# A change to a kernel

A Trainium2 kernel in raw Bass for eight cores. Each change is traced through the code before it is run; then its result is given, and at the end why.

## The inputs

From the reference program:

~~~python
D_MODEL = 1024
BATCH = 16
SEQ = 256
DEPTH = 2
DEC_BATCH = 8
DEC_SEQ = 2048
PAST_LEN = 256
EPS = 1e-6
NEG_INF = -1e30
GRID_W = 64
N_A_LAYERS = (DEPTH + 1) // 2
N_C_LAYERS = DEPTH // 2
H_A = 4
DK_A = 128
DV_A = 128
A_KEY = H_A * DK_A
A_WIDTH = H_A * DV_A
HGRN_CHUNK = 32
H_B = 8
DH_B = 64
B_WIDTH = H_B * DH_B
NA_KH = 8
NA_KW = 16
NA_COL_BLOCK = 16
NA_BAND = NA_COL_BLOCK + NA_KW
NA_N_COL_BLOCKS = GRID_W // NA_COL_BLOCK
CTX_Q_BLOCK = 128
EVEN_SPLITS = (A_KEY, A_KEY, A_KEY, A_WIDTH, A_WIDTH, B_WIDTH, B_WIDTH, B_WIDTH, B_WIDTH)
EVEN_IN = 3 * A_KEY + 2 * A_WIDTH + 4 * B_WIDTH
W_C = 1024
H_C = 8
BW_C = W_C // H_C
CONV_W = 4
RG_C = 8.0
def setup_inputs(seed: int = 0) -> dict:
    key = jax.random.key(seed)
    ks = jax.random.split(key, 24)
    def nrm(k, shape, s):
        return jax.random.normal(k, shape, jnp.float32) * s
    x_prompt = nrm(ks[0], (BATCH, SEQ, D_MODEL), 1.0)
    x_sample = nrm(ks[1], (DEC_BATCH, DEC_SEQ, D_MODEL), 1.0)
    state_hgrn = nrm(ks[2], (DEC_BATCH, N_A_LAYERS, 2, H_A, DK_A, DV_A), 0.5)
    cache_na_k = nrm(ks[3], (DEC_BATCH, N_A_LAYERS, H_B, PAST_LEN, DH_B), 1.0)
    cache_na_v = nrm(ks[4], (DEC_BATCH, N_A_LAYERS, H_B, PAST_LEN, DH_B), 1.0)
    state_rglru = nrm(ks[5], (DEC_BATCH, N_C_LAYERS, 2, W_C), 0.5)
    c = nrm(ks[6], (DEC_BATCH, D_MODEL), 1.0)
    c_ctx = nrm(ks[7], (D_MODEL,), 1.0)
    norm_gain = 1.0 + nrm(ks[8], (DEPTH, D_MODEL), 0.02)
    w_mod = nrm(ks[9], (DEPTH, D_MODEL, 3 * D_MODEL), D_MODEL ** -0.5)
    b_mod = nrm(ks[10], (DEPTH, 3 * D_MODEL), 0.02)
    w_in_even = nrm(ks[11], (N_A_LAYERS, D_MODEL, EVEN_IN), D_MODEL ** -0.5)
    w_out_even = nrm(ks[12], (N_A_LAYERS, A_WIDTH + B_WIDTH, D_MODEL), (A_WIDTH + B_WIDTH) ** -0.5)
    hgrn_lb_logits = nrm(ks[13], (2, N_A_LAYERS + 1, A_KEY), 0.5)
    hgrn_out_gain = 1.0 + nrm(ks[14], (N_A_LAYERS, H_A, DV_A), 0.02)
    na_rel_bias = nrm(ks[15], (N_A_LAYERS, H_B, 2 * NA_KH - 1, 2 * NA_KW - 1), 0.1)
    w_in_odd = nrm(ks[16], (N_C_LAYERS, D_MODEL, 2 * W_C), D_MODEL ** -0.5)
    w_out_odd = nrm(ks[17], (N_C_LAYERS, W_C, D_MODEL), W_C ** -0.5)
    conv_w = nrm(ks[18], (N_C_LAYERS, CONV_W, W_C), CONV_W ** -0.5)
    conv_b = nrm(ks[19], (N_C_LAYERS, W_C), 0.02)
    rg_gate_w = nrm(ks[20], (N_C_LAYERS, 2, 2, H_C, BW_C, BW_C), BW_C ** -0.5)
    rg_gate_b = nrm(ks[21], (N_C_LAYERS, 2, 2, W_C), 0.02)
    a_pow = jax.random.uniform(ks[22], (N_C_LAYERS, 2, W_C), jnp.float32, 0.9, 0.999)
    a_base = a_pow ** (1.0 / RG_C)
    rg_lambda = jnp.log(a_base) - jnp.log1p(-a_base)
    final_gain = 1.0 + nrm(ks[23], (D_MODEL,), 0.02)
    return {'x_prompt': x_prompt, 'x_sample': x_sample, 'state_hgrn': state_hgrn,
            'cache_na_k': cache_na_k, 'cache_na_v': cache_na_v, 'state_rglru': state_rglru,
            'c': c, 'c_ctx': c_ctx, 'norm_gain': norm_gain, 'w_mod': w_mod, 'b_mod': b_mod,
            'w_in_even': w_in_even, 'w_out_even': w_out_even, 'hgrn_lb_logits': hgrn_lb_logits,
            'hgrn_out_gain': hgrn_out_gain, 'na_rel_bias': na_rel_bias,
            'w_in_odd': w_in_odd, 'w_out_odd': w_out_odd, 'conv_w': conv_w, 'conv_b': conv_b,
            'rg_gate_w': rg_gate_w, 'rg_gate_b': rg_gate_b, 'rg_lambda': rg_lambda,
            'final_gain': final_gain}
~~~

## The kernel

This version passes the check below. Parts that the changes do not touch are left out, as marked.

~~~python
import numpy as np
import concourse.bass as bass
import concourse.mybir as mybir
from concourse.bass_utils import run_bass_kernel_spmd
F32 = mybir.dt.float32
BF16 = mybir.dt.bfloat16
AF = mybir.ActivationFunctionType
ALU = mybir.AluOpType
EPS = 1e-6
class Sig:
    def __init__(self, nc, name, book, whole):
        self.sem = nc.alloc_semaphore(name=name)
# ... lines 13 to 15 left out
    def up(self, key, by=1):
        self.n += by
        self.book[key] = self.n
        return self.sem, by
    def at(self, key):
        return self.sem, self.book[key] if self.whole else 1
# ... lines 22 to 31 left out
    def wait_ge(self, sem, value):
        k = id(sem)
        if self.seen.get(k, 0) < value:
            self.e.wait_ge(sem, value)
            self.seen[k] = value
# ... lines 37 to 42 left out
    def f32(self, n):
        n = (n + 1) // 2 * 2
        assert self.off + n <= self.n, (self.name, self.off, n, self.n)
        v = self.t[:, self.off:self.off + n]
        self.off += n
        return v
    def bf16(self, n):
        m = (n + 3) // 4 * 2
        assert self.off + m <= self.n, (self.name, self.off, m, self.n)
        v = self.t[:, self.off:self.off + m].bitcast(BF16)
        self.off += m
        return v[:, 0:n]
    def reset(self):
        self.off = 0
V_COND, V_NG, V_BMOD, V_LBL, V_OG, V_CW, V_CB, V_GB, V_LAM, V_SRG, NV = 0, 16, 32, 80, 96, 100, 132, 140, 172, 188, 204
SEQS = [(0, 2048, 0, [(0, 2048, -1)]), (2048, 512, 1, [(0, 256, 0), (256, 256, 1)])]
BANDS = [0, 8, 24, 32]
def build_once(book, whole):
    nc = bass.Bass("TRN2", target_bir_lowering=False)
    sg = Signals(nc, book, whole)
    def din(name, shape):
        return nc.dram_tensor(name, list(shape), F32, kind="ExternalInput").ap()
    def dout(name, shape):
        return nc.dram_tensor(name, list(shape), F32, kind="ExternalOutput").ap()
# ... lines 67 to 71 left out
    rows = din("rows", [128, 3072])
# ... lines 73 to 76 left out
    w_out_e = din("w_out_e", [1024, 1024])
    w_in_o = din("w_in_o", [1024, 2048])
    w_out_o = din("w_out_o", [1024, 1024])
# ... lines 80 to 84 left out
    o_rg = dout("o_rg", [2, 2, 1024])
    xres = nc.dram_tensor("xres", [2560, 1024], F32, kind="Internal").ap()
    gscr = nc.dram_tensor("gscr", [2, 128, 2048], F32, kind="Internal").ap()
    psum = nc.alloc_psum_tensor("psum", [128, 4096], F32).ap()
    banks = [psum[:, 512 * i:512 * (i + 1)] for i in range(8)]
    PA = Arena(nc, "persist", 25700)
    LA = Arena(nc, "phase", 27400)
# ... lines 92 to 96 left out
    ident_f, ones_f, masks = cst[:, 0:128], cst[:, 128:256], cst[:, 256:512].rearrange("p (d t) -> p d t", d=2)
    ident_b = PA.bf16(128)
# ... lines 99 to 111 left out
    rgfin = PA.f32(32).rearrange("p (s d c) -> p s d c", s=2, d=2)
# ... lines 113 to 123 left out
    plan = [("pre",)]
# ... lines 125 to 131 left out
    for hp in range(4):
# ... lines 133 to 146 left out
    def lay(ph):
        LA.reset()
        L = NS()
# ... lines 150 to 162 left out
        if kind == "hgrn":
# ... lines 164 to 173 left out
            L.N = [[LA.f32(128) for _ in range(9)] for _ in range(2)]
# ... lines 175 to 178 left out
            L.gs = [LA.bf16(512) for _ in range(5)]
            L.sq = LA.f32(512)
            L.rs = [LA.f32(512) for _ in range(2)]
            L.t1 = LA.f32(512)
            L.AB = [[LA.f32(64).rearrange("p (a n) -> p a n", a=2) for _ in range(2)] for _ in range(2)]
# ... lines 184 to 195 stand in the diff
            L.KcT = [LA.bf16(256) for _ in range(2)]
            L.Vc = [LA.bf16(512).rearrange("p (c h m) -> p c h m", c=2, h=2) for _ in range(2)]
            L.rd = LA.f32(512)
# ... lines 199 to 216 stand in the diff
    lays = [lay(ph) for ph in plan]
    def hg_units(h):
        return [(1, h, 0), (0, h, 1), (0, h, 0)]
# ... lines 220 to 233 left out
    def hg_place(si, d, n):
        N = 32 if si == 0 else 8
# ... lines 236 to 319 left out
    AT_KINDS = [("P", 0)] + [k for b in range(4) for k in (("C", b), ("R", 2 * b), ("R", 2 * b + 1))]
    AT_STEPS = [(hp, *k) for hp in range(4) for k in AT_KINDS]
    def at_step(hp, *k):
        return 13 * hp + AT_KINDS.index(k)
    def at_block(n):
        hp, kind, i = AT_STEPS[n]
        return 5 * hp + (0 if kind == "P" else 1 + (i if kind == "C" else i // 2))
    def at_first(n):
        return AT_STEPS[n][1] != "R"
    def at_last(n):
        return AT_STEPS[n][1] == "P" or (AT_STEPS[n][1] == "R" and AT_STEPS[n][2] % 2 == 1)
# ... lines 331 to 333 left out
        return list(range(max(a - 1, 0), min(a + 1, 7) + 1))
    def at_bias(a):
        return [(0, 256, 256), (256, 768, 256)] if a == 0 else [(0, 1024, 256), (256, 256, 256)] if a == 7 else [(0, 0, 768)]
# ... lines 337 to 357 stand in the diff
    AT_X = at_extra()
    at_turns = [x for n in range(-1, 52) for half in AT_X[n] for x in half]
    at_turn = {x: i for i, x in enumerate(at_turns)}
    at_vt = [x for x in at_turns if x[0] == "T"]
    def at_vtbuf(L, hp, b):
        return L.VT[at_vt.index(("T", hp, b)) % 2]
    def at_xbank(x):
        return banks[6 + at_turn[x] % 2]
    def at_taken(x):
        return sg["at_taken_act" if x[0] in ("G", "N", "T") else "at_taken_dve"].at(x)
# ... lines 368 to 376 left out
    def at_o(hh, a, j):
        return grid(banks[4 + hh])[:, 4 * (a % 2):4 * (a % 2) + 4, 16 * j:16 * j + 16]
    def rg_turn(c, d, b, gt):
        return 25 * c + (10 * d + 2 * b + gt if gt is not None else 20 + b)
    def rg_s(L, c, d):
        return L.a[(2 * c + 2) % 3] if d == 0 else L.u[(c + 1) % 2][1]
# ... lines 383 to 386 left out
        return 0 if i < 16 else 1
    def out_x(L, i):
# ... lines 389 to 394 stand in the diff
        def mm8(out, w, c0, n, rhs_of, last):
            for k in range(8):
                ins = pe.matmul(out, lhsT=w[:, k, c0:c0 + n], rhs=rhs_of(k), start=k == 0, stop=k == 7)
            ins.then_inc(*last)
        def turn_tile(p, i, L):
            q.wait_ge(*sg["xn"].at((p, i)))
            if i >= 4 and i % 4 == 0:
# ... lines 402 to 408 stand in the diff
                w = L.wm[cb % 2]
                q.wait_ge(*sg["silub"].at(0))
                q.wait_ge(*sg["wm_dve"].at((l, cb)))
                q.wait_ge(*sg["wm_act"].at((l, cb)))
                if cb < 4:
                    for jj in range(4):
# ... lines 415 to 417 left out
                        for k in range(8):
                            ins = pe.matmul(banks[2 + j % 2][:, 0:2], lhsT=w[:, k, jj * 128:(jj + 1) * 128], rhs=L.silub[:, k, :], start=k == 0, stop=k == 7)
                        ins.then_inc(*sg["mod_mm"].up((l, j)))
                else:
                    q.wait_ge(*sg["screp"].at(0))
                    for c in range(2):
                        if (l, cb) > (0, 4):
                            q.wait_ge(*sg["gate_bc"].at((l, 4, c) if cb == 5 else (0, 5, c)))
                        for k in range(8):
                            ins = pe.matmul(banks[c], lhsT=L.screp[:, k, c, :], rhs=w[:, k, :], start=k == 0, stop=k == 7)
# ... lines 428 to 436 left out
        def hgrn(p, L):
# ... lines 438 to 444 left out
            def V(i):
# ... lines 446 to 453 left out
            def G(si, h, b):
                wait_w(q, ("hg", h))
                mm8(turn("G", si, h, b), wslot["hg", h], 384, 128, lambda k: hTs[si][:, k, 512 * b:512 * (b + 1)], sg["hg_gmm"].up((si, h, b)))
            def Q(u, b):
# ... lines 458 to 526 left out
        def attn(p, L):
# ... lines 528 to 558 left out
            def S(n):
                hp, kind, i = AT_STEPS[n]
                QT, KT = L.QT[hp % 2], L.KT[hp % 2]
# ... lines 562 to 582 left out
                else:
                    for ci, ch in enumerate(at_chunks(i)):
                        q.wait_ge(*sg["at_taken_dve"].at(("K", hp, ch // 2)))
                        for j in range(4):
                            for hh in range(2):
# ... lines 588 to 591 left out
                                if ch == at_chunks(i)[-1] and j == 3:
                                    ins.then_inc(*sg["at_s"].up((n, hh)))
            def PV(n):
# ... lines 595 to 598 left out
                elif kind == "P":
                    q.wait_ge(*sg["at_taken_dve"].at(("V", hp, 4)))
                else:
                    for ch in at_chunks(i):
                        q.wait_ge(*sg["at_taken_dve"].at(("V", hp, ch // 2)))
                for hh in range(2):
# ... lines 605 to 611 left out
                    elif kind == "P":
                        for seg in range(2):
                            for c in range(2):
                                ins = pe.matmul(banks[4 + hh][:, 256 * seg:256 * (seg + 1)], lhsT=L.Vp[:, 2 * seg + c, hh, :], rhs=P[:, 512 * seg + 256 * c:512 * seg + 256 * (c + 1)], start=c == 0, stop=c == 1)
# ... lines 616 to 623 left out
            for n in range(52):
# ... lines 625 to 627 left out
                if n >= 1:
                    PV(n - 1)
                for x in AT_X[n][1]:
# ... lines 631 to 636 stand in the diff
                    if i >= 2:
                        q.wait_ge(*sg["out_res"].at((p, i - 2, half)))
                    for k in range(8):
                        q.wait_ge(*sg["woutg"].at((p, c, k)))
                        ins = pe.matmul(banks[2 * (i % 2) + half], lhsT=yT_all[:, k, 128 * i:128 * (i + 1)], rhs=L.woutg[c][:, k, 512 * half:512 * (half + 1)], start=k == 0, stop=k == 7)
# ... lines 642 to 647 left out
        def rg(p, L):
# ... lines 649 to 661 left out
            def gates(c, d, b):
                q.wait_ge(*sg["rg_xcb"].at((c, b // 4)))
# ... lines 664 to 682 left out
        for p, ph in enumerate(plan):
# ... lines 684 to 686 left out
    def act_program(act):
# ... lines 688 to 718 left out
        def hgrn(p, L):
# ... lines 720 to 734 left out
            def LN(u, d):
# ... lines 736 to 744 left out
                act.activation(out=dst, in_=halves(L.th[d][:, 0:64 * n], n), func=AF.Ln, scale=nhoml[:, d, u[1]:u[1] + 1],
                               bias=fbias[:, d, u[1]:u[1] + 1]).then_inc(*sg["hg_ln"].up((u, d)))
# ... lines 747 to 764 left out
            def MC(si, h, d, g):
                if d == 1 and h >= 1:
                    q.wait_ge(*sg["hg_o"].at((si, h - 1, g, 1)))
                for n in hg_blocks(d, g):
                    j = hg_place(si, d, n)
                    link = hg_link(si, h, d, j)
                    if not hg_starts(si, j):
                        if j == 0:
                            q.wait_ge(*sg["hg_Sx"].at((h, d)))
                            src = L.Sx[d]
                        else:
                            q.wait_ge(*sg["hg_N"].at((si, h, d, j - 1)))
                            src = hg_state(L, d, link - 1)
# ... lines 778 to 814 left out
        def attn(p, L):
            def X(x):
# ... lines 817 to 835 left out
                elif x[0] == "N":
# ... lines 837 to 839 left out
                    q.wait_ge(*sg["at_x"].at(x))
                    act.activation(out=L.stage[n % 2], in_=at_xbank(x), func=AF.Copy).then_inc(*sg["at_taken_act"].up(x))
            def E(n, hh):
# ... lines 843 to 845 left out
                if kind == "R":
                    w = 256 * len(at_chunks(i))
                    q.wait_ge(*sg["at_add"].at((n, hh)))
                    act.activation(out=L.P[hh][n % 2][:, 0:w], in_=L.sb[hh][:, 0:w], func=AF.Exp).then_inc(*sg["at_p"].up((n, hh)))
                else:
                    q.wait_ge(*sg["at_s"].at((n, hh)))
                    act.activation(out=L.P[hh][n % 2], in_=psum[:, 1024 * hh:1024 * (hh + 1)], func=AF.Exp).then_inc(*sg["at_p"].up((n, hh)))
            def D(n):
# ... lines 854 to 857 left out
                for hh in range(2):
                    q.wait_ge(*sg["at_pv"].at((n, hh)))
                    act.activation(out=rd[64 * hh:64 * hh + 64, :], in_=banks[4 + hh][64 - 64 * hh:128 - 64 * hh, :], func=AF.Ln).then_inc(*sg["at_ln"].up((m, hh)))
# ... lines 861 to 864 left out
            for n in range(52):
# ... lines 866 to 870 left out
                    D(n - 1)
                for x in AT_X[n][1]:
# ... lines 873 to 878 stand in the diff
                if l == 0 and i >= 5 and i % 4 == 1:
                    turned(p, 1, i // 4 - 1)
            if l == 0:
                turned(p, 1, 4)
        def rg(p, L):
            def tap(c):
                xc = L.xc[c % 2]
                for s_, cols in ((0, slice(0, 2048)), (1, slice(2048, 2560))):
                    for b in (range(4) if s_ == 0 else (4,)):
                        q.wait_ge(*sg["rg_xmm"].at((c, b)))
                    if c >= 2:
                        q.wait_ge(*sg["rg_v"].at((c - 2, 1)))
                        q.wait_ge(*sg["rg_xcb"].at((c - 2, s_)))
                    act.activation(out=xc[:, cols], in_=psum[:, cols], func=AF.Identity, scale=cw[:, 2, c:c + 1],
                                   bias=vt[:, V_CB + c:V_CB + c + 1]).then_inc(*sg["rg_tap"].up((c, s_)))
            def tanh(c, d):
                a, u = L.a[(2 * c + d) % 3], L.u[c % 2][d]
                if 2 * c + d >= 3:
                    before = 2 * c + d - 3
                    q.wait_ge(*sg["rg_scan"].at((before // 2, before % 2)))
                if c >= 1:
                    q.wait_ge(*sg["rg_mul"].at((c - 1, d)))
                if c >= 2 and d == 0:
                    q.wait_ge(*sg["rg_y"].at(c - 2))
                for b in range(5):
                    for gt, dst in ((0, a), (1, u)):
                        q.wait_ge(*sg["rg_gtmm"].at((c, d, b, gt)))
                        act.activation(out=dst[:, RG_BLOCKS[b]], in_=banks[5 + rg_turn(c, d, b, gt) % 3], func=AF.Tanh, scale=0.5,
                                       bias=gbh[:, d, gt, c:c + 1]).then_inc(*sg["rg_taken"].up((c, d, b, gt)))
            def silu(c, b):
                if b == 0 and c >= 1:
                    q.wait_ge(*sg["rg_y"].at(c - 1))
                q.wait_ge(*sg["rg_gmm"].at((c, b)))
                act.activation(out=L.gs[:, RG_BLOCKS[b]], in_=banks[5 + rg_turn(c, 0, b, None) % 3], func=AF.Silu).then_inc(*sg["rg_taken"].up((c, 0, b, None)))
            def decay(c):
                for d in range(2):
                    a = L.a[(2 * c + d) % 3]
                    q.wait_ge(*sg["rg_taken"].at((c, d, 4, 1)))
                    act.activation(out=a, in_=a, func=AF.Exp, scale=cc4[:, d, c:c + 1], bias=cc4[:, d, c:c + 1]).then_inc(*sg["rg_a"].up((c, d)))
                for d in range(2):
                    q.wait_ge(*sg["rg_a"].at((c, d)))
                    if c >= 1:
                        q.wait_ge(*(sg["rg_scan"].at((c - 1, 1)) if d == 0 else sg["rg_sum"].at(c - 1)))
                    act.activation(out=rg_s(L, c, d), in_=L.a[(2 * c + d) % 3], func=AF.Square).then_inc(*sg["rg_a2"].up((c, d)))
                for d in range(2):
                    s_ = rg_s(L, c, d)
# ... lines 925 to 945 left out
        act.activation(out=cc1, in_=cc1, func=AF.Ln, bias=1.0).then_inc(*sg["cc_sp"].up(0))
        for p, ph in enumerate(plan):
# ... lines 948 to 950 left out
    def dve_program(dve):
        q = Once(dve)
        def tt(out, in0, in1, op):
            return dve.tensor_tensor(out=out, in0=in0, in1=in1, op=op)
        def ts(out, in0, s1, op0, s2=None, op1=None):
            if op1 is None:
                return dve.tensor_scalar(out=out, in0=in0, scalar1=s1, scalar2=None, op0=op0)
            return dve.tensor_scalar(out=out, in0=in0, scalar1=s1, scalar2=s2, op0=op0, op1=op1)
        def stt(out, in0, s, in1, op0, op1):
            return dve.scalar_tensor_tensor(out=out, in0=in0, scalar=s, in1=in1, op0=op0, op1=op1)
        def scan(out, d0, d1, initial):
            return dve.tensor_tensor_scan(out=out, data0=d0, data1=d1, initial=initial, op0=ALU.mult, op1=ALU.add)
        def turned(p, l, g):
            q.wait_ge(*sg["xnT"].at((p, 4 * g + 3)))
            q.wait_ge(*sg["Amod"].at(l))
            c = out_cond(4 * g)
            for k in range(4, 8):
                ins = ts(hT_all[:, k, 512 * g:512 * (g + 1)], out_turned(k), Amod[:, l, c, k:k + 1], ALU.mult, s2=fm[:, l, k, c:c + 1], op1=ALU.add)
            ins.then_inc(*sg["hT_dve"].up((p, g)))
        def scale_rows(p, i, xt, L):
            ssq, rstd = L.stats[:, 2 * i:2 * i + 1], L.stats[:, 2 * i + 1:2 * i + 2]
# ... lines 972 to 980 stand in the diff
                if n >= 2:
                    l0, cb0 = PRE_W[n - 2][1:]
                    q.wait_ge(*(sg["mod_mm"].at((l0, 4 * cb0 + 3)) if cb0 < 4 else sg["gate_mm"].at((l0, cb0, 1))))
                q.wait_ge(*sg[f"wraw{2 * (n % 2)}"].at((p, n)))
                dve.tensor_copy(out=L.wm[cb % 2][:, 0:4, :], in_=L.raw[2 * (n % 2)]).then_inc(*sg["wm_dve"].up((l, cb)))
            def take(l, cb):
                if cb < 4:
                    for j in range(4 * cb, 4 * cb + 4):
                        q.wait_ge(*sg["mod_mm"].at((l, j)))
                        ts(fm[:, l, j, :], banks[2 + j % 2][:, 0:2], bmod[:, l, j:j + 1], ALU.add).then_inc(*sg["fm"].up((l, j)))
                    if cb == 3:
                        q.wait_ge(*sg["fm"].at((l, 15)))
                        for c in range(2):
                            ins = stt(Amod[:, l, c, :], fm[:, l, 8:16, c], 1.0, ngain[:, l, :], ALU.add, ALU.mult)
# ... lines 995 to 997 left out
                if l == 1:
                    q.wait_ge(*sg["gscr"].at(0))
                for c in range(2):
                    q.wait_ge(*sg["gate_mm"].at((l, cb, c)))
                    n0 = (cb - 4) * 512
                    tt(L.gate_bc[:, c, n0:n0 + 512], banks[c], L.rowt[:, 1024 * l + n0:1024 * l + n0 + 512], ALU.add).then_inc(*sg["gate_bc"].up((l, cb, c)))
# ... lines 1004 to 1029 left out
        def hgrn(p, L):
# ... lines 1031 to 1038 left out
            def K(u, d):
# ... lines 1040 to 1110 left out
            def CH(si, h, d, g):
                m = hg_nth["KV", si, h, d, g]
                q.wait_ge(*sg["hg_kv"].at((m, "all")))
                for n in hg_blocks(d, g):
# ... lines 1115 to 1122 left out
                    else:
                        if j == 0:
                            q.wait_ge(*sg["hg_Sx"].at((h, d)))
                            src = L.Sx[d]
                        else:
                            q.wait_ge(*sg["hg_N"].at((si, h, d, j - 1)))
                            src = hg_state(L, d, link - 1)
# ... lines 1130 to 1154 left out
        def attn(p, L):
            def X(x):
                bk = at_xbank(x)
                if x[0] in ("Q", "K"):
# ... lines 1159 to 1164 left out
                    else:
                        KT = L.KT[hp % 2][:, 1024 * b:]
# ... lines 1167 to 1200 left out
            def Y(n):
# ... lines 1202 to 1204 left out
                if m >= 1:
                    q.wait_ge(*sg["at_y"].at(m - 1))
                for hh in range(2):
                    hs = slice(64 * hh, 64 * hh + 64)
                    tt(num[hs, :], banks[4 + hh][hs, :], L.rd[hs, :], ALU.mult).then_inc(*sg["at_num"].up((m, hh)))
                q.wait_ge(*sg["at_num"].at((m, 1)))
                q.wait_ge(*sg["at_taken_act"].at(("G", hp, 4 if m % 5 == 0 else m % 5 - 1)))
                tt(yT_all[:, 4 + hp, at_cols(m)], num, L.gs[hp % 2][:, at_cols(m)], ALU.mult).then_inc(*sg["at_y"].up(m))
# ... lines 1213 to 1224 left out
        def out(p, l, L):
            def add(i):
                q.wait_ge(*sg[f"xin{i // 2 % 3}"].at((p, i // 2)))
                xt = out_x(L, i)
                for half in range(2):
                    hsl = slice(512 * half, 512 * (half + 1))
                    q.wait_ge(*sg["out_mm"].at((p, i, half)))
                    tt(xt[:, hsl], banks[2 * (i % 2) + half], xt[:, hsl], ALU.add).then_inc(*sg["out_res"].up((p, i, half)))
            def final(i):
                xt = out_x(L, i)
                ssq, rstd = L.stats[:, 2 * i:2 * i + 1], L.stats[:, 2 * i + 1:2 * i + 2]
                q.wait_ge(*sg["rms"].at((p, i)))
                dve.reciprocal(out=rstd, in_=ssq).then_inc(*sg["rstd"].up((p, i)))
                q.wait_ge(*sg["rstd"].at((p, i)))
                stt(xt, xt, rstd, L.fg, ALU.mult, ALU.mult).then_inc(*sg["y_rows"].up((p, i)))
            def scale(i):
                if l == 1:
                    final(i)
# ... lines 1243 to 1264 stand in the diff
        def rg(p, L):
            def taps(c):
                xc = L.xc[c % 2]
                for s_, (t0, T, n) in enumerate(((0, 2048, 1), (2048, 256, 2))):
                    xb = psum[:, t0:t0 + n * T].rearrange("p (s t) -> p s t", s=n)
                    xo = xc[:, t0:t0 + n * T].rearrange("p (s t) -> p s t", s=n)
                    q.wait_ge(*sg["rg_tap"].at((c, s_)))
                    for j, (o0, o1, i0, i1) in ((0, (2, T, 0, T - 2)), (1, (1, T, 0, T - 1)), (3, (0, T - 1, 1, T))):
                        if j:
                            q.wait_ge(*sg["rg_tap3"].at((c, s_, 0 if j == 1 else 1)))
                        ins = stt(xo[:, :, o0:o1], xb[:, :, i0:i1], cw[:, j, c:c + 1], xo[:, :, o0:o1], ALU.mult, ALU.add)
                        if j < 3:
                            ins.then_inc(*sg["rg_tap3"].up((c, s_, j)))
                    ins.then_inc(*sg["rg_xc"].up((c, s_)))
            def v(c, d):
                u = L.u[c % 2][d]
                q.wait_ge(*sg["rg_taken"].at((c, d, 4, 1)))
                q.wait_ge(*sg["rg_xc"].at((c, 1)))
# ... lines 1283 to 1288 stand in the diff
                    if d == 0:
                        ins = scan(u[:, sl], a[:, sl], u[:, sl], init)
# ... lines 1291 to 1296 stand in the diff
                tt(yT_all[:, c, :], L.u[c % 2][0], L.gs, ALU.mult).then_inc(*sg["rg_y"].up(c))
            taps(0)
            for c in range(8):
# ... lines 1300 to 1305 stand in the diff
                    taps(c + 1)
                if c >= 1:
# ... lines 1308 to 1313 stand in the diff
        dve.tensor_copy(out=ident_b, in_=ident_f).then_inc(*sg["cbf"].up(0))
        q.wait_ge(*sg["vt"].at(0))
        tt(lb, lbl[:, :, 0, :], lbl[:, :, 1, :], ALU.subtract).then_inc(*sg["lb_diff"].up(0))
        q.wait_ge(*sg["lb"].at(0))
        ts(oml, lb, -1.0, ALU.mult, s2=1.0, op1=ALU.add).then_inc(*sg["oml"].up(0))
        q.wait_ge(*sg["oml"].at(0))
        ts(homl, oml, 0.5, ALU.mult, s2=1e-30, op1=ALU.max).then_inc(*sg["homl"].up(0))
        ts(nhoml, oml, -0.5, ALU.mult).then_inc(*sg["homl"].up(1))
        ts(fbias, lb, 1.2e-7, ALU.max).then_inc(*sg["homl"].up(2))
        q.wait_ge(*sg["homl"].at(2))
        dve.reciprocal(out=rhoml, in_=homl).then_inc(*sg["hconst"].up(0))
        tt(fbias, fbias, nhoml, ALU.subtract).then_inc(*sg["hconst"].up(1))
        q.wait_ge(*sg["cc_sp"].at(0))
        ts(cc4, cc1, -4.0, ALU.mult)
        ts(gbh, gb, 0.5, ALU.mult)
        for p, ph in enumerate(plan):
            stages[ph[0]](p, *ph[1:], lays[p])
            dve.drain().then_inc(*sg["phase_end"].up(("dve", p)))
            dve.wait_ge(sg["phase_end"].sem, 5 * (p + 1))
    def pool_program(pool):
        q = Once(pool)
        nextw = [0]
        def load_w(n):
            wid, first, last, src, parts = wuses[n]
            nextw[0] = n + 1
            for c0, m, off in parts:
                pool.dma_start(out=wbuf[n % 2][:, :, off:off + m], in_=src[:, :, c0:c0 + m]).then_inc(*sg[f"w{n % 2}"].up(wid, 16))
# ... lines 1341 to 1344 left out
        def nothing(p, *a):
            pass
        def attn(p, L):
            def cached(hp):
                if hp >= 2:
                    q.wait_ge(*sg["at_x"].at(("KC", hp - 2)))
                    q.wait_ge(*sg["at_pv"].at((at_step(hp - 2, "C", 3), 1)))
# ... lines 1352 to 1358 left out
            pool.memset(L.Vc[1], 1.0).then_inc(*sg["at_ones"].up(1))
            cached(0)
            pool.memset(L.Vp, 1.0)
# ... lines 1362 to 1371 stand in the diff
            for d in range(2):
                pool.memset(L.c[d], 0.0).then_inc(*sg["hg_zero0"].up(d))
            for a in range(2):
# ... lines 1375 to 1378 left out
            q.wait_ge(*sg["hg_vmm"].at([x for x in hg_turns if x[0] == "V"][-1][1]))
# ... lines 1380 to 1386 left out
        def rg(p, L):
# ... lines 1388 to 1391 left out
            def cast(c):
                for s_, cols in ((0, slice(0, 2048)), (1, slice(2048, 2560))):
                    q.wait_ge(*sg["rg_xc"].at((c, s_)))
# ... lines 1395 to 1413 stand in the diff
            for c in range(8):
                if c + 2 < 8:
                    if c >= 2:
                        q.wait_ge(*sg["rg_gmm"].at((c - 2, 4)))
# ... lines 1418 to 1432 stand in the diff
                load_w(nextw[0])
            stages[ph[0]](p, *ph[1:], lays[p])
            pool.drain().then_inc(*sg["phase_end"].up(("pool", p)))
            pool.wait_ge(sg["phase_end"].sem, 5 * (p + 1))
    def sp_program(sp):
        q = Once(sp)
        def pre(p, L):
            sp.dma_start(out=L.rowt, in_=rows[:, 0:2048]).then_inc(*sg["rowt"].up(0, 16))
            for x in PRE_STEPS:
                if x[0] == "X":
                    jp = x[1]
                    if jp >= 2:
                        q.wait_ge(*sg["xn"].at((p, 2 * jp - 3)))
                    sp.dma_start(out=L.xin[jp % 2], in_=xall[256 * jp:256 * (jp + 1), :].rearrange("(j p) n -> p j n", p=128)).then_inc(*sg[f"xin{jp % 2}"].up((p, jp), 16))
                    continue
                l, cb = x[1:]
                n = PRE_W.index(x)
                src = w_mod[l].rearrange("(k p) n -> p k n", p=128)
                for half, done in ((0, "wm_dve"), (1, "wm_act")):
# ... lines 1452 to 1454 left out
                    sp.dma_start(out=L.raw[r], in_=src[:, 4 * half:4 * half + 4, cb * 512:(cb + 1) * 512]).then_inc(*sg[f"wraw{r}"].up((p, n), 16))
                if (l, cb) == (1, 1):
                    for c in range(2):
                        q.wait_ge(*sg["gate_bc"].at((0, 5, c)))
                    sp.dma_start(out=gscr[0], in_=L.gate_bc.rearrange("p c n -> p (c n)")).then_inc(*sg["gscr"].up(0, 16))
            for c in range(2):
                q.wait_ge(*sg["gate_bc"].at((1, 5, c)))
            sp.dma_start(out=gscr[1], in_=L.gate_bc.rearrange("p c n -> p (c n)")).then_inc(*sg["gscr"].up(1, 16))
            q.wait_ge(*sg["gscr"].at(1))
        def hgrn(p, L):
            for h in range(4):
                for d in range(2):
                    if h >= 1:
                        q.wait_ge(*sg["hg_Sx"].at((h - 1, d)))
                    sp.dma_start(out=L.Sin[d], in_=st_h[d, h]).then_inc(*sg[f"S_in{d}"].up(h, 16))
                for d, seg in ((1, 1), (1, 0), (0, 0), (0, 1)):
                    q.wait_ge(*sg["hg_fin"].at((h, d, seg)))
                    sp.dma_start(out=o_sh[seg, d, h], in_=L.Sout[d][seg]).then_inc(*sg[f"o_sh{d}{seg}"].up(h, 16))
# ... lines 1473 to 1475 left out
        def attn(p, L):
            for hp in range(4):
                if hp >= 2:
                    q.wait_ge(*sg["at_add"].at((at_step(hp - 2, "R", 7), 1)))
                sp.dma_start(out=L.bias[hp % 2], in_=pm[:, hp * 2560:(hp + 1) * 2560].rearrange("p (h q) -> p h q", h=2)).then_inc(*sg[f"bias{hp % 2}"].up(hp, 16))
            for n in range(8):
                which, i = n // 4, n % 4
                q.wait_ge(*sg["at_taken_act"].at(("N", which, i)))
                sp.dma_start(out=(o_k, o_v)[which][i // 2, :, (i % 2) * 128:(i % 2 + 1) * 128, :].rearrange("h t d -> t h d"),
                             in_=L.stage[n % 2].rearrange("p (h d) -> p h d", d=64)).then_inc(*sg[f"okv{n % 2}"].up((p, n), 16))
            for j in range(2):
                q.wait_ge(*sg[f"okv{j}"].at((p, 6 + j)))
# ... lines 1488 to 1494 stand in the diff
                    if l == 0:
                        q.wait_ge(*sg["xn"].at((p, 2 * jp - 5)))
# ... lines 1497 to 1518 stand in the diff
                else:
                    q.wait_ge(*sg["out_res"].at((p, 2 * jp + 1, 1)))
                sp.dma_start(out=dst[256 * jp:256 * (jp + 1), :].rearrange("(j p) n -> p j n", p=128), in_=L.xin[jp % 3]).then_inc(*sg[f"xst{jp % 3}"].up((l, jp), 16))
                if jp + 3 < 10:
                    load(jp + 3)
# ... lines 1524 to 1530 stand in the diff
        for p, ph in enumerate(plan):
            stages[ph[0]](p, *ph[1:], lays[p])
            sp.drain().then_inc(*sg["phase_end"].up(("sp", p)))
            sp.wait_ge(sg["phase_end"].sem, 5 * (p + 1))
        sp.wait_ge(*sg["o_rg"].at(0))
# ... lines 1536 to 1586 left out
def kernel(x_prompt, x_sample, state_hgrn, cache_na_k, cache_na_v, state_rglru, c, c_ctx, norm_gain,
# ... lines 1588 to 1595 left out
    rows = np.empty((128, 3072), np.float32)
# ... lines 1597 to 1623 left out
    R = res.results
# ... lines 1625 to 1633 left out
~~~

## The check

Each version is built for the chip and then run in the instruction-level simulator with its race detector on. The run must end, and the outputs must be finite and agree with the reference within bounds. A version can fail by a data race, a semaphore race, a deadlock, NaN or inf, wrong values, a read of memory that it has not written, or a refusal by the build. The simulator fills memory that was never written with NaN and refuses most reads of bytes that still belong to an earlier tile. The race detector takes semaphore waits and drains, with what follows from them, as order. Queue order serves between TensorE's matmuls and transposes, except in the row-tile case below; on another engine it does not order a compute instruction's write after an earlier compute instruction's read, whatever the distance. It also counts as data races, when nothing orders them, two engines on one PSUM bank and 32-partition quadrant, reads included; two matmuls from different row tiles of one tiling mode into one bank and quadrant; and two Pool instructions in which different Q7 cores both read or both write the same 16 partitions, the cores being counted from each operand's start partition. A wait on an engine's compute instruction covers its earlier compute instructions. Most reads of SBUF or PSUM bytes last written under another tensor's name are refused, padding included.

## Change 1, to the kernel above

~~~diff
--- before.py
+++ after.py
@@ -184,12 +184,13 @@
             L.dec = [[LA.f32(32) for _ in range(2)] for _ in range(2)]
             L.BH = [LA.f32(2) for _ in range(2)]
         if kind == "attn":
-            L.QT, L.gs = ([LA.bf16(2560) for _ in range(2)] for _ in range(2))
-            L.KT = [LA.bf16(4608) for _ in range(2)]
+            L.QT, L.gs, L.KT, L.bias = ([None, None] for _ in range(4))
+            for n in range(2):
+                L.QT[n], L.gs[n], L.KT[n] = LA.bf16(2560), LA.bf16(2560), LA.bf16(4608)
+                L.bias[n] = LA.f32(2 * 1280).rearrange("p (h q) -> p h q", h=2)
             L.VT = [LA.bf16(1024) for _ in range(2)]
             L.Vb = LA.bf16(8 * 4 * 256).rearrange("p (a j h m) -> p a j h m", a=8, j=4, h=2)
             L.Vp = LA.bf16(4 * 256).rearrange("p (i h m) -> p i h m", i=4, h=2)
-            L.bias = [LA.f32(2 * 1280).rearrange("p (h q) -> p h q", h=2) for _ in range(2)]
             L.sb = [LA.f32(768) for _ in range(2)]
             L.P = [[LA.bf16(1024) for _ in range(2)] for _ in range(2)]
             L.kc = [LA.bf16(256).rearrange("p (c m) -> p c m", c=2) for _ in range(2)]
@@ -199,18 +200,22 @@
             L.num = LA.f32(512)
             L.stage = [LA.f32(512) for _ in range(2)]
         if kind == "out":
+            L.gate = LA.f32(2048).rearrange("p (c n) -> p c n", c=2)
+            L.raw = [LA.f32(1024) for _ in range(8)]
             L.woutg = [LA.bf16(8 * 1024).rearrange("p (k n) -> p k n", k=8) for _ in range(2)]
-            L.raw = [LA.f32(1024) for _ in range(4)]
-            L.gate = LA.f32(2048).rearrange("p (c n) -> p c n", c=2)
             L.xin = [LA.f32(2048).rearrange("p (j n) -> p j n", j=2) for _ in range(3)]
-            L.fg = LA.f32(1024)
             L.junk = LA.bf16(1024)
-            L.xn = [LA.bf16(1024) for _ in range(8)]
             L.stats = LA.f32(40)
+            if ph[1] == 0:
+                L.xn = [LA.bf16(1024) for _ in range(4)]
+            else:
+                L.fg = LA.f32(1024)
+                L.fin = LA.f32(128)
         if kind == "rg":
             L.xc = [LA.f32(2560) for _ in range(2)]
+            L.u = [[LA.f32(2560) for _ in range(2)] for _ in range(2)]
             L.a = [LA.f32(2560) for _ in range(3)]
-            L.u = [[LA.f32(2560) for _ in range(2)] for _ in range(2)]
+            L.xc[1], L.u[0][0] = L.u[0][0], L.xc[1]
             L.xcb, L.gs = LA.bf16(2560), LA.bf16(2560)
             L.gw = [LA.bf16(512).rearrange("p (n j) -> p n j", j=128) for _ in range(2)]
         return L
@@ -337,21 +342,20 @@
     def at_vfree(hp, b):
         return at_step(hp, "P", 0) if b == 4 else at_step(hp, "R", min(2 * b + 2, 7))
     def at_extra():
-        first = [("KC", 0), ("Q", 0, 4), ("K", 0, 4), ("T", 0, 4)] + [("G", 0, b) for b in range(2)] + [("V", 0, 4)] + [("G", 0, b) for b in range(2, 5)]
-        for b in range(2):
-            first += [("T", 0, b), ("Q", 0, b), ("K", 0, b), ("V", 0, b)]
-        first += [("Q", 0, 2), ("K", 0, 2), ("Q", 0, 3), ("K", 0, 3), ("T", 0, 2)]
+        first = [("Q", 0, 4), ("K", 0, 4), ("T", 0, 4), ("Q", 0, 0), ("K", 0, 0), ("V", 0, 4), ("T", 0, 0), ("KC", 0), ("K", 0, 1), ("V", 0, 0), ("T", 0, 1)]
+        first += [("G", 0, b) for b in range(5)] + [("V", 0, 1)]
         out = {-1: (first, [])}
         for hp in range(4):
-            rows = [([("V", hp, 2)], [("T", hp, 3)])]
+            Q, K, T, V = ([(w, hp, b) for b in range(5)] for w in "QKTV")
+            rows = [([Q[1]], [T[2]]), ([K[2]], [Q[2]]), ([V[2]], [T[3]]), ([K[3]], [Q[3]])]
+            own = V[3]
             if hp < 3:
                 G, Q, K, T, V = ([(w, hp + 1, b) for b in range(5)] for w in "GQKTV")
-                rows += [([("V", hp, 3)], [Q[0]]), ([T[4]], [K[0]]), ([V[4]], [G[0]]), ([G[1]], [G[2]]), ([G[3]], [G[4]]), ([T[0]], [Q[1]]),
-                         ([V[0]], [K[1]]), ([Q[2]], [K[2]]), ([T[1]], [Q[3]]), ([V[1]], [K[3]]), ([Q[4]], [K[4]]), ([T[2]], [("KC", hp + 1)])]
+                rows += [([own], [Q[4]]), ([K[4]], [T[4]]), ([Q[0]], [K[0]]), ([V[4]], [T[0]]), ([("KC", hp + 1)], [K[1]]), ([V[0]], [T[1]]),
+                         ([], G), ([], []), ([V[1]], [])]
             else:
                 N = [("N", w, i) for w in range(2) for i in range(4)]
-                rows += [([("V", hp, 3)], [N[0]]), ([], [N[1]]), ([], [N[2]]), ([], [N[3]]), ([], []), ([], []), ([], []),
-                         ([], [N[4]]), ([], [N[5]]), ([], [N[6]]), ([], [N[7]]), ([], [])]
+                rows += [([own], [])] + [([], [n]) for n in N]
             for s_, r in enumerate(rows):
                 out[13 * hp + s_] = r
         return out
@@ -389,6 +393,13 @@
         return L.xin[i // 2 % 3][:, i % 2, :]
     def out_turned(k):
         return banks[4 + k // 2].bitcast(BF16)[:, 512 * (k % 2):512 * (k % 2 + 1)]
+    def out_loaded(l, k):
+        return sg[f"wout{k}" if l == 1 or k >= 5 else f"wout_early{k}"]
+    def load_gate(e, l):
+        e.dma_start(out=lays[plan.index(("out", l))].gate.rearrange("p c n -> p (c n)"), in_=gscr[l]).then_inc(*sg[f"gate_t{l}"].up(l, 16))
+    def load_wout(e, l, k):
+        src = (w_out_e, w_out_o)[l]
+        e.dma_start(out=lays[plan.index(("out", l))].raw[k], in_=src[k * 128:(k + 1) * 128, :]).then_inc(*out_loaded(l, k).up((l, k), 16))
     RG_BLOCKS = [slice(512 * b, 512 * (b + 1)) for b in range(5)]
     def pe_program(pe):
         q = Once(pe)
@@ -402,7 +413,7 @@
                 q.wait_ge(*sg["hT_act"].at((p, i // 4 - 1)))
                 q.wait_ge(*sg["hT_dve"].at((p, i // 4 - 1)))
             for k in range(8):
-                ins = pe.transpose(out=out_turned(k)[:, 128 * (i % 4):128 * (i % 4 + 1)], in_=L.xn[i % 8][:, 128 * k:128 * (k + 1)], identity=ident_b)
+                ins = pe.transpose(out=out_turned(k)[:, 128 * (i % 4):128 * (i % 4 + 1)], in_=L.xn[i % len(L.xn)][:, 128 * k:128 * (k + 1)], identity=ident_b)
             ins.then_inc(*sg["xnT"].up((p, i)))
         def pre(p, L):
             def W(l, cb):
@@ -631,6 +642,8 @@
                     X(x)
             PV(51)
         def out(p, l, L):
+            if l == 1:
+                pe.transpose(out=banks[4][0:32, 0:128], in_=rgfin.rearrange("p s d c -> p (s d c)"), identity=ident_f).then_inc(*sg["rg_turned"].up(0))
             for i in range(20):
                 c = out_cond(i)
                 for half in range(2):
@@ -873,6 +886,9 @@
                     X(x)
             D(51)
         def out(p, l, L):
+            if l == 1:
+                q.wait_ge(*sg["rg_turned"].at(0))
+                act.activation(out=L.fin[0:32, :], in_=banks[4][0:32, 0:128], func=AF.Copy).then_inc(*sg["rg_last"].up(0))
             for i in range(20):
                 q.wait_ge(*sg["out_res"].at((p, i, 1)))
                 rms(p, i, out_x(L, i), L.junk, L.stats[:, 2 * i:2 * i + 1])
@@ -972,9 +988,9 @@
             q.wait_ge(*sg["rms"].at((p, i)))
             dve.reciprocal(out=rstd, in_=ssq).then_inc(*sg["rstd"].up((p, i)))
             q.wait_ge(*sg["rstd"].at((p, i)))
-            if i >= 8:
-                q.wait_ge(*sg["xnT"].at((p, i - 8)))
-            ts(L.xn[i % 8], xt, rstd, ALU.mult).then_inc(*sg["xn"].up((p, i)))
+            if i >= len(L.xn):
+                q.wait_ge(*sg["xnT"].at((p, i - len(L.xn))))
+            ts(L.xn[i % len(L.xn)], xt, rstd, ALU.mult).then_inc(*sg["xn"].up((p, i)))
         def pre(p, L):
             def cast(l, cb):
                 n = PRE_W.index(("W", l, cb))
@@ -1243,22 +1259,21 @@
                 else:
                     scale_rows(p, i, out_x(L, i), L)
             def gated(c, k):
-                q.wait_ge(*sg[f"wraw{k % 4}"].at((p, k)))
-                tt(L.woutg[c][:, k, :], L.raw[k % 4], L.gate[:, c, :], ALU.mult).then_inc(*sg["woutg"].up((p, c, k)))
-            q.wait_ge(*sg["gate_t"].at(p))
-            for c, ks in ((0, range(4)), (1, range(4)), (0, range(4, 8))):
-                for k in ks:
-                    gated(c, k)
+                q.wait_ge(*out_loaded(l, k).at((l, k)))
+                tt(L.woutg[c][:, k, :], L.raw[k], L.gate[:, c, :], ALU.mult).then_inc(*sg["woutg"].up((p, c, k)))
+            q.wait_ge(*sg[f"gate_t{l}"].at(l))
+            for k in range(8):
+                gated(0, k)
             if l == 1:
                 q.wait_ge(*sg["fg"].at(p))
             for i in range(20):
                 add(i)
                 if i >= 1:
                     scale(i - 1)
-                if 2 <= i < 6:
-                    gated(1, i + 2)
-                if l == 0 and i >= 6 and i % 4 == 2:
+                if l == 0 and i >= 5 and i % 4 == 1:
                     turned(p, 1, i // 4 - 1)
+                if i in (2, 3, 4, 6, 7, 8, 10, 11):
+                    gated(1, (2, 3, 4, 6, 7, 8, 10, 11).index(i))
             scale(19)
             if l == 0:
                 turned(p, 1, 4)
@@ -1283,6 +1298,9 @@
                 stt(u, u, 1.0, L.xc[c % 2], ALU.add, ALU.mult).then_inc(*sg["rg_v"].up((c, d)))
             def scans(c, d):
                 a, u = L.a[(2 * c + d) % 3], L.u[c % 2][d]
+                q.wait_ge(*sg["rg_v"].at((c, d)))
+                q.wait_ge(*sg["rg_s"].at((c, d)))
+                tt(u, u, rg_s(L, c, d), ALU.mult).then_inc(*sg["rg_mul"].up((c, d)))
                 q.wait_ge(*sg["rg_mul"].at((c, d)))
                 for t0, T, init in ((0, 2048, srg[:, d, c:c + 1]), (2048, 256, 0.0), (2304, 256, 0.0)):
                     sl = slice(t0, t0 + T)
@@ -1291,6 +1309,14 @@
                     else:
                         ins = scan(u[:, sl][:, ::-1], a[:, sl][:, ::-1], u[:, sl][:, ::-1], init)
                 ins.then_inc(*sg["rg_scan"].up((c, d)))
+            def total(c):
+                for d in range(2):
+                    q.wait_ge(*sg["rg_scan"].at((c, d)))
+                    last = L.u[c % 2][d][:, 2048:2560].rearrange("p (s t) -> p s t", s=2)[:, :, 255 if d == 0 else 0]
+                    ins = dve.tensor_copy(out=rgfin[:, :, d, c], in_=last)
+                ins.then_inc(*sg["rg_fin"].up(c))
+                q.wait_ge(*sg["rg_fin"].at(c))
+                tt(L.u[c % 2][0], L.u[c % 2][0], L.u[c % 2][1], ALU.add).then_inc(*sg["rg_sum"].up(c))
             def y(c):
                 q.wait_ge(*sg["rg_sum"].at(c))
                 q.wait_ge(*sg["rg_taken"].at((c, 0, 4, None)))
@@ -1300,6 +1326,7 @@
                 if c >= 1:
                     scans(c - 1, 0)
                     scans(c - 1, 1)
+                    total(c - 1)
                 v(c, 0)
                 v(c, 1)
                 if c + 1 < 8:
@@ -1308,6 +1335,7 @@
                     y(c - 1)
             scans(7, 0)
             scans(7, 1)
+            total(7)
             y(7)
         stages = dict(pre=pre, hgrn=hgrn, attn=attn, out=out, rg=rg)
         q.wait_ge(*sg["cst"].at(0))
@@ -1362,10 +1390,17 @@
             pool.memset(L.Vb, 1.0).then_inc(*sg["at_ones"].up("V"))
             cached(1)
             for hp in range(4):
-                q.wait_ge(*sg["at_x"].at(("T", hp, 3)))
+                q.wait_ge(*sg["at_x"].at(("Q", hp, 3)))
                 load_w(worder[[("at", 2), ("at", 3), ("kv", 0), ("kv", 1)][hp]])
                 if hp < 2:
                     cached(hp + 2)
+                if hp == 2:
+                    q.wait_ge(*sg["at_s"].at((at_step(2, "R", 7), 1)))
+                    q.wait_ge(*sg["at_add"].at((at_step(2, "R", 7), 1)))
+                    q.wait_ge(*sg["at_y"].at(14))
+                    load_gate(pool, 0)
+                    for k in range(5):
+                        load_wout(pool, 0, k)
             q.wait_ge(*sg["at_x"].at(("N", 0, 3)))
             load_w(worder["rg", 0])
         def hgrn(p, L):
@@ -1395,19 +1430,6 @@
                     if c >= 1:
                         q.wait_ge(*sg["rg_gtmm"].at((c - 1, 1, 4, 1)))
                     pool.tensor_copy(out=L.xcb[:, cols], in_=L.xc[c % 2][:, cols]).then_inc(*sg["rg_xcb"].up((c, s_)))
-            def mul(c, d):
-                u = L.u[c % 2][d]
-                q.wait_ge(*sg["rg_v"].at((c, d)))
-                q.wait_ge(*sg["rg_s"].at((c, d)))
-                pool.tensor_tensor(out=u, in0=u, in1=rg_s(L, c, d), op=ALU.mult).then_inc(*sg["rg_mul"].up((c, d)))
-            def total(c):
-                for d in range(2):
-                    q.wait_ge(*sg["rg_scan"].at((c, d)))
-                    last = L.u[c % 2][d][:, 2048:2560].rearrange("p (s t) -> p s t", s=2)[:, :, 255 if d == 0 else 0]
-                    ins = pool.tensor_copy(out=rgfin[:, :, d, c], in_=last)
-                ins.then_inc(*sg["rg_fin"].up(c))
-                q.wait_ge(*sg["rg_fin"].at(c))
-                pool.tensor_tensor(out=L.u[c % 2][0], in0=L.u[c % 2][0], in1=L.u[c % 2][1], op=ALU.add).then_inc(*sg["rg_sum"].up(c))
             gates(0)
             gates(1)
             cast(0)
@@ -1418,15 +1440,8 @@
                     load_w(worder["rg", c + 2])
                 if c >= 1 and c + 1 < 8:
                     gates(c + 1)
-                if c >= 1:
-                    mul(c - 1, 0)
-                    mul(c - 1, 1)
-                    total(c - 1)
                 if c + 1 < 8:
                     cast(c + 1)
-            mul(7, 0)
-            mul(7, 1)
-            total(7)
         stages = dict(pre=pre, hgrn=hgrn, attn=attn, out=nothing, rg=rg)
         for p, ph in enumerate(plan):
             while nextw[0] < len(wuses) and (nextw[0] < 2 or wuses[nextw[0] - 2][2] < p) and p >= 1:
@@ -1488,7 +1503,6 @@
         def out(p, l, L):
             src = xall if l == 0 else xres
             dst = xres if l == 0 else y_all
-            wsrc = w_out_e if l == 0 else w_out_o
             def load(jp):
                 if jp >= 3:
                     q.wait_ge(*sg[f"xst{jp % 3}"].at((l, jp - 3)))
@@ -1497,22 +1511,16 @@
                 if l == 1:
                     q.wait_ge(*sg[f"xst{jp % 3}"].at((0, jp)))
                 sp.dma_start(out=L.xin[jp % 3], in_=src[256 * jp:256 * (jp + 1), :].rearrange("(j p) n -> p j n", p=128)).then_inc(*sg[f"xin{jp % 3}"].up((p, jp), 16))
-            sp.dma_start(out=L.gate.rearrange("p c n -> p (c n)"), in_=gscr[l]).then_inc(*sg["gate_t"].up(p, 16))
-            for k in range(8):
-                if k >= 4:
-                    q.wait_ge(*sg["woutg"].at((p, 1, k - 4)))
-                sp.dma_start(out=L.raw[k % 4], in_=wsrc[k * 128:(k + 1) * 128, :]).then_inc(*sg[f"wraw{k % 4}"].up((p, k), 16))
-                if k == 3:
-                    load(0)
+            for k in range(5 if l == 0 else 3, 8):
+                load_wout(sp, l, k)
+            load(0)
             if l == 1:
                 sp.dma_start(out=L.fg, in_=rows[:, 2048:3072]).then_inc(*sg["fg"].up(p, 16))
             load(1)
             load(2)
             if l == 1:
-                for s_ in range(2):
-                    for d in range(2):
-                        sp.dma_start(out=o_rg[s_, d].rearrange("(c p o) -> p c o", p=128, o=1), in_=rgfin[:, s_, d, :].unsqueeze(2),
-                                     allow_slow_non_contiguous=True).then_inc(*sg["o_rg"].up(0, 16))
+                q.wait_ge(*sg["rg_last"].at(0))
+                sp.dma_start(out=o_rg.rearrange("s d (c p) -> (s d c) p", p=128), in_=L.fin[0:32, :]).then_inc(*sg["o_rg"].up(0, 16))
             for jp in range(10):
                 if l == 1:
                     q.wait_ge(*sg["y_rows"].at((p, 2 * jp + 1)))
@@ -1524,7 +1532,12 @@
             for jp in range(7, 10):
                 q.wait_ge(*sg[f"xst{jp % 3}"].at((l, jp)))
         def rg(p, L):
-            pass
+            q.wait_ge(*sg["rg_v"].at((6, 1)))
+            q.wait_ge(*sg["rg_xcb"].at((6, 1)))
+            q.wait_ge(*sg["rg_y"].at(6))
+            load_gate(sp, 1)
+            for k in range(3):
+                load_wout(sp, 1, k)
         stages = dict(pre=pre, hgrn=hgrn, attn=attn, out=out, rg=rg)
         sp.dma_start(out=cst, in_=consts).then_inc(*sg["cst"].up(0, 16))
         sp.dma_start(out=vt, in_=vecs).then_inc(*sg["vt"].up(0, 16))
~~~

### Trace

1. Hunks in order.
- `lay`, attn: QT, gs, KT, bias interleaved per parity.
- `lay`, out: gate first, eight `raw`, then woutg, xin, junk, stats; four `xn` for l=0, `fg` and `fin` for l=1.
- `lay`, rg: u before a, then `L.xc[1]` and `L.u[0][0]` swapped.
- `at_extra`: new projection order.
- New helpers `out_loaded`, `load_gate`, `load_wout`; semaphores `gate_t0/1`, `wout{k}`, `wout_early{k}`.
- `turn_tile` and `scale_rows`: ring `len(L.xn)`.
- PE and ACT `out`: transpose of rgfin through bank 4 into `L.fin`.
- DVE `out`: new order of `gated` and `turned`.
- DVE `rg`: takes over mul and total from Pool.
- Pool `attn`: waits on Q 3, and the early load at hp 2.
- SP `out` and `rg`: fewer loads, one o_rg store, early load for l=1.

2. Space, in words of 27400. For out l=0: gate 2048, raw to 10240, woutg to 18432, xin to 24576, junk to 25088, stats to 25128, xn to 27176. That leaves 224 words, 896 bytes. For l=1, fg ends at 26152 and fin at 26280. The rg total, 26112, and attn's total are unchanged by reordering.

3. Does the early load for l=0 hit live attn data? It covers words 0 to 2048 (gate) and 2048 to 7168 (raw 0..4). In attn, QT[0] is 0–1280, gs[0] 1280–2560, KT[0] 2560–4864, bias[0] 4864–7424. All are parity 0, last used by hp 2; hp 3 uses parity 1, from 7424. The waits are `at_s` of R 7 with hh 1 (last PE read of QT and KT), `at_add` of the same step (bias read), and `at_y` 14 (block 5*2+4, last read of gs). The bias load for hp 3 goes to bias[1]. All three readers are covered.

4. Can those waits hang Pool? cached(3) was called at hp 1; kv 0 is loaded before the waits. The step is number 38, finishing about n=39 or 40. kv 1 is loaded after Q(3,3), issued at step 42, and N starts at row 5, step 44. Nothing before step 39 needs a later Pool action.

5. Is gscr[0] ready for a Pool DMA? SP waits `gscr` at(1), 32, before its phase end in pre; the second store follows gate_bc(1,5), which DVE issues after `gscr` at(0). Both stores have landed. DVE in out waits `gate_t0` and `wout_early{k}`, each a single DMA of 16; k 5..7 come from SP on `wout5..7`, reaching 16 for l=0 and 32 for l=1. Pool and SP share no semaphore here.

6. The new `at_extra`. Rows for hp<3: four plus nine, 13; for hp 3: four plus one plus eight, 13. Every Q, K, T, V (0..4), G and KC appears once per hp: Q1,K2,Q2,K3,Q3,T2,T3,V2,V3 in the own half, the rest one hp earlier or in `first`.
Needs: P at step 0 uses Q4,K4,V4, issued before. C0,R0,R1 use Q0,K0,K1 and V0,V1: before. C1 (step 4) uses Q1, row 0. R3 (step 6, chunks 2,3,4) uses K2, row 1, and V2, row 2. C2 (step 7) uses Q2, row 1. R5 (step 9, chunks 4,5,6) uses K3, row 3, and V3, row 4. C3 (step 10) uses Q3, row 3.

7. Do VT's two buffers alternate safely? T order is 4,0,1,2,3 per hp. T1 reuses T4's slot after V4; T2 reuses T0's after V0; T3 reuses T1's after V1; the next T4 reuses T2's after V2 (row 2 against row 5); T0 reuses T3's after V3 (row 4 against row 7). Every V precedes its overwriter in program order, so no wait can circle.

8. V overwrites of the previous head pair: V0' at row 9 against R2, step 5; V1' at row 12 against R4, step 8; V4' at row 7 against P; V2' and V3' in the next hp against R6 and R7. PV for each is issued earlier on PE. For QT[(hp+1)%2], Q4' at row 4 has its matmul after S of hp-1 in PE order, so the DVE's wait on the projection covers the read. For gs, G' at row 10 follows the V0' bank turn, which DVE takes after Y of hp-1. The X bodies are partly left out.

9. Weights: Pool now waits `at_x` of (Q,hp,3). In the order K3,Q3 of row 3, Q3 is the last projection of hp; V3 reads VT. T3 in row 2 would have been too early, and the wait moved with the order. Loads of at 2 (after step 3) precede their use at hp 1 row 4.

10. rg early load for l=1: words 0–2048 and 2048–5120. xc[0] is 0–2560, and after the swap u[0][0] is 2560–5120, xc[1] 5120–7680. Chunk 6 is the last user of xc[0] and u[0][0]. SP waits rg_v(6,1) (DVE reads of xc), rg_xcb(6,1) (Pool's cast read) and rg_y(6) (last read of u[0][0]). For c=7, rg_s is a[1] and u[0][1], at 7680 up: outside. tap(8) does not exist. Covered.

11. mul and total on DVE. scans(c,0) waits rg_v and rg_s, multiplies, then scans after rg_mul. Does moving mul(c,1) behind scan(c,0) make a cycle? ACT's tanh(c+1,1) waits rg_mul(c,1) and already waited rg_scan(c,0); rg_s(c,1) comes from decay(c), whose square waits only rg_sum(c-1), produced earlier on DVE. tanh(c+1,0) waits rg_mul(c,0), so decay(c) has to precede it on ACT anyway; the tail of decay and the loop are left out. total waits both scans, copies to rgfin, waits rg_fin, then adds; y waits rg_sum. WAR on u is closed by rg_fin and rg_mul.
Pool's cast(c+1) waits rg_xc and rg_gtmm itself, so the removed blocks carried no order it lacks.

12. out loop. c=1 is used by PE from i=16; gated(1,k) ends at i=11, so no hang. Every raw slot is written once. xn ring of 4: scale(i-1) waits xnT(i-5). turned at i=5 needs xnT(3), whose xn comes at i=4. PE's lag is left out, but PE may run mm(7) once out_res(5) is done, so a lag up to four tiles passes; ACT already turns at the same i after rms(5). Later turns: 9, 13, 17, then g=4 after the loop.

13. rgfin transpose: fp32 [128,32] into banks[4][0:32,0:128], fp32 identity; all 32 columns are written by total for c 0..7, behind the phase barrier. ACT waits `rg_turned`, SP waits `rg_last`. Row (s d c), column p matches `"s d (c p) -> (s d c) p"`. Matmuls use banks 0–3, so bank 4 has no other user for l=1. The final o_rg wait takes its value from the book.

14. Weighing: no fault was found. The riskiest access is the Pool DMA over parity-0 attn buffers, closed by `q.wait_ge(*sg["at_y"].at(14))` with the at_s and at_add waits. The leftover doubt sits in omitted waits in attn's X bodies and PE's lag in out. The forecast is a pass.

Verdict before the run: it passes the check (chance of passing: 83 in 100).

### Result

The version passed the check. It also gave the right result on a Trainium2 chip.

## Why change 1 passed

A near version deadlocked:

~~~text
DeadlockException: Deadlock detected!
simulate(): machine quiescent with 5 timeline(s) still parked — deadlock:
  Core 0: DVE waits for PL, PL waits for DVE.
  Core 0: DVE is stuck at I-10476 (EventSemaphore, just before kernel.py:999): wraw0 (Sem210) is 16 and must be >= 32. PL I-13700 (DMACopy, kernel.py:400) would add 16, but comes 83 instructions after I-13617, where PL is stuck; 6 more instructions would add to it.
  Core 0: PL is stuck at I-13617 (EventSemaphore, just before kernel.py:1366): fm (Sem105) is 0 and must be >= 16. DVE I-10481 (TensorScalarPtr, kernel.py:971) would add 1, but comes 5 instructions after I-10476, where DVE is stuck; 31 more instructions would add to it.
[cut]
~~~

From that version to this one:

~~~diff
--- before.py
+++ after.py
@@ -394,9 +394,11 @@
     def out_turned(k):
         return banks[4 + k // 2].bitcast(BF16)[:, 512 * (k % 2):512 * (k % 2 + 1)]
+    def out_loaded(l, k):
+        return sg[f"wout{k}" if l == 1 or k >= 5 else f"wout_early{k}"]
     def load_gate(e, l):
-        e.dma_start(out=lays[plan.index(("out", l))].gate.rearrange("p c n -> p (c n)"), in_=gscr[l]).then_inc(*sg["gate_t"].up(l, 16))
+        e.dma_start(out=lays[plan.index(("out", l))].gate.rearrange("p c n -> p (c n)"), in_=gscr[l]).then_inc(*sg[f"gate_t{l}"].up(l, 16))
     def load_wout(e, l, k):
         src = (w_out_e, w_out_o)[l]
-        e.dma_start(out=lays[plan.index(("out", l))].raw[k], in_=src[k * 128:(k + 1) * 128, :]).then_inc(*sg[f"wraw{k}"].up(("out", l, k), 16))
+        e.dma_start(out=lays[plan.index(("out", l))].raw[k], in_=src[k * 128:(k + 1) * 128, :]).then_inc(*out_loaded(l, k).up((l, k), 16))
     RG_BLOCKS = [slice(512 * b, 512 * (b + 1)) for b in range(5)]
     def pe_program(pe):
@@ -1258,7 +1260,7 @@
                     scale_rows(p, i, out_x(L, i), L)
             def gated(c, k):
-                q.wait_ge(*sg[f"wraw{k}"].at(("out", l, k)))
+                q.wait_ge(*out_loaded(l, k).at((l, k)))
                 tt(L.woutg[c][:, k, :], L.raw[k], L.gate[:, c, :], ALU.mult).then_inc(*sg["woutg"].up((p, c, k)))
-            q.wait_ge(*sg["gate_t"].at(l))
+            q.wait_ge(*sg[f"gate_t{l}"].at(l))
             for k in range(8):
                 gated(0, k)
~~~

The weakest place is the wait value of the early weight loads. `up` stores the running count of one semaphore in the order in which the code is built, and `at`, where `whole` is set, returns that count. It therefore equals the run-time count only if the increments booked up to that key land before any booked later.

In the near version `load_wout` raised `wraw{k}`, which SP also raises for the `w_mod` loads of `pre`. Pool's load runs late, in `attn`, but was booked before SP's first load (inferred from the message and from the definition order; the calls are left out). DVE's first wait on `wraw0` thus asked for 32. The message shows it: `wraw0` is 16 "and must be >= 32", and "PL I-13700 (DMACopy, kernel.py:400) would add 16". Pool stood at `fm` >= 16, which DVE adds only after that wait.

The passing version has `out_loaded`: `f"wout{k}" if l == 1 or k >= 5 else f"wout_early{k}"`. Pool alone raises `wout_early0` to `wout_early4`. SP alone raises `wout{k}`: 16 for k 0 to 4, then 16 and 32 for k 5 to 7. `wraw` stays with SP. `gate_t` is split in the same way; the message does not involve it.

The rule comes from the printed `up` and `at`, with the message. A run of the near version on a chip: not run.

The trace in hindsight. The forecast was right. Step 5 decides it: one engine per semaphore, with counts 16 and 32 that recount correctly. It did not say why sharing would break, since booked counts follow build order, and step 14 named the Pool DMA over attn buffers as the riskiest access instead.

One step is false in its words. Step 11: "whose square waits only rg_sum(c-1)"; the square also waits `rg_a` at (c, d), raised by ACT's own earlier Exp, so its conclusion stands.

Steps 8, 11 and 12 leaned on left-out lines: the attn X bodies, the tail of `decay` with ACT's loop, and PE's lag in `out`. The pass settles these doubts for the simulator, and the reported chip run gave the right result.

To carry over. When a load moves to another engine in a kernel whose wait values are counted while the code is built, check for each semaphore that its increments are booked in the order in which they run; a second engine on the same name can raise the value that an earlier wait asks for.
